# Earlier transposes of the mLSTM half of y, a finer-grained start of the output projection, and later per-head square sums

A Trainium2 kernel in raw Bass, reviewed for correctness before it was run.

## The reference

~~~python
import jax, jax.numpy as jnp
from jax import lax
import numpy as np
D_MODEL = 2048
BATCH = 1
SEQ = 256
DEPTH = 1
GRID_W = 64
CTX_LEN = 256
F_WIDTH = D_MODEL // 2
F_GROUPS = 4
F_GW = F_WIDTH // F_GROUPS
M_HEADS = 8
M_WIDTH = D_MODEL // 2
M_DV = M_WIDTH // M_HEADS
M_DK = M_DV // 2
QK_WIDTH = 2 * M_HEADS * M_DK
N_GATES = 4 * M_HEADS
PROJ_WIDTH = F_WIDTH + QK_WIDTH + M_WIDTH + M_WIDTH + N_GATES
MIX_WIDTH = F_WIDTH + M_WIDTH
CHUNK = 64
CONV_K = 3
N_KEYS = 128
N_EXPERTS = N_KEYS * N_KEYS
PEER_HEADS = 8
PEER_TOPK = 16
PEER_QDIM = 256
PEER_BLOCK = 128
N_MOD = 6
EPS = 1e-6
kernel_name = 'hybrid_fnet_mlstm_peer_dit'
def rmsnorm(x, g):
    xf = x.astype(jnp.float32)
    y = xf * lax.rsqrt(jnp.mean(xf * xf, axis=-1, keepdims=True) + EPS)
    return (y * g.astype(jnp.float32)).astype(x.dtype)
def modulate(h, shift, scale):
    return h * (1 + scale) + shift
def split_proj(p, b_gate):
    o1 = F_WIDTH
    o2 = o1 + QK_WIDTH
    o3 = o2 + M_WIDTH
    o4 = o3 + M_WIDTH
    return p[..., :o1], p[..., o1:o2], p[..., o2:o3], p[..., o3:o4], p[..., o4:] + b_gate
def fourier_mix(u, g):
    B_, T, _ = u.shape
    uf = u.astype(jnp.float32).reshape(B_, T, F_GROUPS, F_GW)
    y = jnp.fft.fft2(uf, axes=(1, 3), norm='ortho').real
    return rmsnorm(y, g.reshape(F_GROUPS, F_GW)).reshape(B_, T, F_WIDTH).astype(u.dtype)
def conv_latent(u, w, rows):
    B_ = u.shape[0]
    img = u.reshape(B_, rows, GRID_W, QK_WIDTH)
    y = lax.conv_general_dilated(img, w[:, :, None, :].astype(u.dtype), (1, 1), 'SAME',
                                 dimension_numbers=('NHWC', 'HWIO', 'NHWC'),
                                 feature_group_count=QK_WIDTH)
    return y.reshape(u.shape)
def conv_context(u, w):
    y = lax.conv_general_dilated(u, w[CONV_K // 2][:, None, :].astype(u.dtype), (1,), 'SAME',
                                 dimension_numbers=('NWC', 'WIO', 'NWC'),
                                 feature_group_count=QK_WIDTH)
    return y
def mlstm_chunkwise(q, k, v, ig, lf, state):
    B_, H_, T, dk = q.shape
    dv = v.shape[-1]
    nc = T // CHUNK
    q = q.reshape(B_, H_, nc, CHUNK, dk)
    k = k.reshape(B_, H_, nc, CHUNK, dk)
    v = v.reshape(B_, H_, nc, CHUNK, dv)
    ig = ig.reshape(B_, H_, nc, CHUNK)
    lf = lf.reshape(B_, H_, nc, CHUNK)
    b = jnp.cumsum(lf, axis=-1)
    b_end = b[..., -1]
    a = b_end[..., None] - b + ig
    m_loc = jnp.max(a, axis=-1)
    kw = k * jnp.exp(a - m_loc[..., None])[..., None]
    C_chunk = jnp.einsum('bhcsk,bhcsv->bhckv', kw, v)
    n_chunk = jnp.sum(kw, axis=3)
    def step(carry, inp):
        C, n, m = carry
        Cc, ncnk, mc, be = inp
        m_new = jnp.maximum(be + m, mc)
        f_old = jnp.exp(be + m - m_new)
        f_new = jnp.exp(mc - m_new)
        C_new = f_old[..., None, None] * C + f_new[..., None, None] * Cc
        n_new = f_old[..., None] * n + f_new[..., None] * ncnk
        return (C_new, n_new, m_new), (C, n, m)
    xs = (jnp.moveaxis(C_chunk, 2, 0), jnp.moveaxis(n_chunk, 2, 0),
          jnp.moveaxis(m_loc, 2, 0), jnp.moveaxis(b_end, 2, 0))
    final, (C_prev, n_prev, m_prev) = lax.scan(step, state, xs)
    C_prev = jnp.moveaxis(C_prev, 0, 2)
    n_prev = jnp.moveaxis(n_prev, 0, 2)
    m_prev = jnp.moveaxis(m_prev, 0, 2)
    tri = jnp.tril(jnp.ones((CHUNK, CHUNK), dtype=bool))
    D = jnp.where(tri, b[..., :, None] - b[..., None, :] + ig[..., None, :], -jnp.inf)
    g = b + m_prev[..., None]
    m_j = jnp.maximum(g, jnp.max(D, axis=-1))
    S = jnp.einsum('bhcjk,bhcsk->bhcjs', q, k) * jnp.exp(D - m_j[..., None])
    inter = jnp.exp(g - m_j)
    num = inter[..., None] * jnp.einsum('bhcjk,bhckv->bhcjv', q, C_prev) + jnp.einsum('bhcjs,bhcsv->bhcjv', S, v)
    den = inter * jnp.einsum('bhcjk,bhck->bhcj', q, n_prev) + jnp.sum(S, axis=-1)
    h = num / jnp.maximum(jnp.abs(den), jnp.exp(-m_j))[..., None]
    return h.reshape(B_, H_, T, dv), final
def mlstm_mix(qk, v, o, gates, g, states):
    B_, T, _ = qk.shape
    heads = lambda t, d: t.astype(jnp.float32).reshape(B_, T, M_HEADS, d).transpose(0, 2, 1, 3)
    q = heads(qk[..., :QK_WIDTH // 2], M_DK)
    k = heads(qk[..., QK_WIDTH // 2:], M_DK) * (M_DK ** -0.5)
    vh = heads(v, M_DV)
    gt = gates.astype(jnp.float32).reshape(B_, T, 4, M_HEADS).transpose(2, 0, 3, 1)
    h_f, st_f = mlstm_chunkwise(q, k, vh, gt[0], jax.nn.log_sigmoid(gt[1]), states[0])
    rev = lambda t: jnp.flip(t, axis=2)
    h_b, st_b = mlstm_chunkwise(rev(q), rev(k), rev(vh), rev(gt[2]),
                                rev(jax.nn.log_sigmoid(gt[3])), states[1])
    h = (h_f + rev(h_b)).transpose(0, 2, 1, 3)
    h = rmsnorm(h, g.reshape(M_HEADS, M_DV)).reshape(B_, T, M_WIDTH)
    y = h * jax.nn.sigmoid(o.astype(jnp.float32))
    return y.astype(v.dtype), (st_f, st_b)
def peer(h, w_query, sub_keys, expert_u, expert_v):
    shape = h.shape
    blocks = h.reshape(-1, PEER_BLOCK, D_MODEL)
    def block(xb):
        q = (xb @ w_query).reshape(PEER_BLOCK, PEER_HEADS, 2, PEER_QDIM // 2)
        s = jnp.einsum('thpd,hpnd->thpn', q, sub_keys)
        sv, si = lax.top_k(s, PEER_TOPK)
        cand = (sv[:, :, 0, :, None] + sv[:, :, 1, None, :]).reshape(PEER_BLOCK, PEER_HEADS, PEER_TOPK * PEER_TOPK)
        cidx = (si[:, :, 0, :, None] * N_KEYS + si[:, :, 1, None, :]).reshape(PEER_BLOCK, PEER_HEADS, PEER_TOPK * PEER_TOPK)
        top_s, pos = lax.top_k(cand, PEER_TOPK)
        idx = jnp.take_along_axis(cidx, pos, axis=-1)
        gate = jax.nn.softmax(top_s.astype(jnp.float32), axis=-1)
        act = jax.nn.gelu(jnp.einsum('thkd,td->thk', expert_u[idx], xb).astype(jnp.float32))
        return jnp.einsum('thk,thkd->td', (gate * act).astype(xb.dtype), expert_v[idx])
    return lax.map(block, blocks).reshape(shape)
def setup_inputs(seed: int = 0) -> dict:
    key = jax.random.key(seed)
    ks = jax.random.split(key, 20)
    nrm = lambda k, shape, s: jax.random.normal(k, shape, jnp.float32) * s
    L, D = DEPTH, D_MODEL
    f_bias = jnp.linspace(3.0, 6.0, M_HEADS, dtype=jnp.float32)
    i_bias = jnp.zeros((M_HEADS,), jnp.float32)
    gate_base = jnp.concatenate([i_bias, f_bias, i_bias, f_bias])
    return {
        'x': nrm(ks[0], (BATCH, SEQ, D), 1.0),
        'c': nrm(ks[1], (BATCH, D), 1.0),
        'ctx': nrm(ks[2], (BATCH, CTX_LEN, D), 1.0),
        'c_ctx': nrm(ks[3], (D,), 1.0),
        'w_mod': nrm(ks[4], (L, D, N_MOD * D), 0.5 * D ** -0.5),
        'b_mod': nrm(ks[5], (L, N_MOD * D), 0.02),
        'g_norm_mix': 1.0 + nrm(ks[6], (L, D), 0.02),
        'g_norm_ffn': 1.0 + nrm(ks[7], (L, D), 0.02),
        'w_in': nrm(ks[8], (L, D, PROJ_WIDTH), D ** -0.5),
        'b_gate': gate_base + nrm(ks[9], (L, N_GATES), 0.1),
        'conv_qk': nrm(ks[10], (L, CONV_K, CONV_K, QK_WIDTH), 1.0 / CONV_K),
        'g_fourier': 1.0 + nrm(ks[11], (L, F_WIDTH), 0.02),
        'g_mlstm': 1.0 + nrm(ks[12], (L, M_WIDTH), 0.02),
        'w_out': nrm(ks[13], (L, MIX_WIDTH, D), MIX_WIDTH ** -0.5),
        'w_query': nrm(ks[14], (L, D, PEER_HEADS * PEER_QDIM), D ** -0.5),
        'sub_keys': nrm(ks[15], (L, PEER_HEADS, 2, N_KEYS, PEER_QDIM // 2), (PEER_QDIM // 2) ** -0.5),
        'expert_u': nrm(ks[16], (L, N_EXPERTS, D), D ** -0.5),
        'expert_v': nrm(ks[17], (L, N_EXPERTS, D), 1.0),
        'g_final': 1.0 + nrm(ks[18], (D,), 0.02),
    }
def reference(x, c, ctx, c_ctx, w_mod, b_mod, g_norm_mix, g_norm_ffn, w_in, b_gate, conv_qk,
              g_fourier, g_mlstm, w_out, w_query, sub_keys, expert_u, expert_v, g_final):
    B_, T, _ = x.shape
    rows = T // GRID_W
    zero = (jnp.zeros((B_, M_HEADS, M_DK, M_DV), jnp.float32),
            jnp.zeros((B_, M_HEADS, M_DK), jnp.float32),
            jnp.zeros((B_, M_HEADS), jnp.float32))
    for l in range(DEPTH):
        last = l == DEPTH - 1
        mod = jax.nn.silu(c) @ w_mod[l] + b_mod[l]
        mod_c = jax.nn.silu(c_ctx) @ w_mod[l] + b_mod[l]
        sh1, sc1, ga1, sh2, sc2, ga2 = jnp.split(mod[:, None, :], N_MOD, axis=-1)
        csh1, csc1, cga1, csh2, csc2, cga2 = jnp.split(mod_c, N_MOD)
        pc = modulate(rmsnorm(ctx, g_norm_mix[l]), csh1, csc1) @ w_in[l]
        four_c, qk_c, v_c, o_c, gates_c = split_proj(pc, b_gate[l])
        qk_c = jax.nn.silu(conv_context(qk_c, conv_qk[l]))
        y_mc, ctx_states = mlstm_mix(qk_c, v_c, o_c, gates_c, g_mlstm[l], (zero, zero))
        p = modulate(rmsnorm(x, g_norm_mix[l]), sh1, sc1) @ w_in[l]
        four, qk, v, o, gates = split_proj(p, b_gate[l])
        qk = jax.nn.silu(conv_latent(qk, conv_qk[l], rows))
        y_m, _ = mlstm_mix(qk, v, o, gates, g_mlstm[l], ctx_states)
        y = jnp.concatenate([fourier_mix(four, g_fourier[l]), y_m], axis=-1) @ w_out[l]
        x = x + ga1 * y
        h2 = modulate(rmsnorm(x, g_norm_ffn[l]), sh2, sc2)
        x = x + ga2 * peer(h2, w_query[l], sub_keys[l], expert_u[l], expert_v[l])
        if not last:
            yc = jnp.concatenate([fourier_mix(four_c, g_fourier[l]), y_mc], axis=-1) @ w_out[l]
            ctx = ctx + cga1 * yc
            hc2 = modulate(rmsnorm(ctx, g_norm_ffn[l]), csh2, csc2)
            ctx = ctx + cga2 * peer(hc2, w_query[l], sub_keys[l], expert_u[l], expert_v[l])
    return rmsnorm(x, g_final)
_drawn_inputs = setup_inputs
def setup_inputs(seed=0):
    import zlib
    import numpy as np
    out = dict(_drawn_inputs(seed))
    spreads = {}
    factors = {'g_norm_mix': 3.939,
     'g_fourier': 46.945,
     'g_mlstm': 74.277,
     'g_final': 23.292,
     'g_norm_ffn': 12.7}
    for name, (base, spread) in spreads.items():
        noise = np.random.default_rng([zlib.crc32(name.encode()), seed]).standard_normal(out[name].shape)
        drawn = base * np.exp(spread * noise) if base else spread * noise
        out[name] = __import__('jax').numpy.asarray(drawn.astype(out[name].dtype))
    for name, factor in factors.items():
        out[name] = (out[name] * factor).astype(out[name].dtype)
    return out
~~~

## The kernel before

This version passed the check below.

Parts that the change does not touch are left out, as marked.

~~~python
from contextlib import ExitStack
import numpy as np
import concourse.bass as bass
from concourse import mybir
from concourse.alu_op_type import AluOpType as ALU
F32 = mybir.dt.float32
U32 = mybir.dt.uint32
ACT = mybir.ActivationFunctionType
AX_X = mybir.AxisListType.X
P = 128
D = 2048
KB = D // P
T = 256
TB = T // P
GRID_W = 64
ROWS = T // GRID_W
CH = 512
KH = KB // 2
FW = D // 2
FG = 4
GW = FW // FG
MH = 8
DV = 128
DK = 64
EPS = 1e-6
PH = 8
NK = 128
TOPK = 16
FAR = -1e30
LOWEST = -3e38
HALF = T // 2 + 1
SINES = T // 2 - 1
SCORE_BANKS = ((0, 1), (2, 7))
FN_BANKS = ((5, 6), (0, 1))
ROW_SUM_BEHIND = [20, 31]
SPREAD_ORDER = (0, 1, 2, 3)
RANKS = TB * PH * TOPK
BLOCK_RANKS = PH * TOPK
EARLY_SLOTS = (4, 7, 8, 6) * 5
MIDDLE_SLOTS = (2, 3, 0, 1, 4, 7, 8, 6)
LATE_SLOTS = (2, 3, 0, 1, 4, 6, 5)
FIRST_SLOTS = EARLY_SLOTS + 2 * MIDDLE_SLOTS
LEAD = 40
FIRST_V = 9
LAG = 4
U_SLOTS, V_SLOTS = 9, 7
CLOSING = 24
SOFT_FIRST = 3
SOFT_AT = {16: 3, 36: 4, 60: 5} | {g * TOPK + 3: g + 1 for g in range(5, TB * PH - 1)}
NORM_AT = {52: 3, 64: 4, 77: 5} | {g * TOPK + TOPK // 2: g + 1 for g in range(5, TB * PH - 1)}
Y_BLOCKS = [*range(KB // 2, KB), *range(KB // 2)]
Y_BANKS = (0, 1, 3, 4, 0, 1, 3, 4, 4, 5, 6, 3, 4, 5, 6, 3)
Y_BEFORE = (None, None, None, None, 0, 1, 2, 3, 7, None, None, 6, 8, 9, 10, 11)
HALVES = (1, 0)
KEY_BANKS = (0, 1, 4, 5)
H2T_BANKS = ((4, 5, 6, 7), (4, 5, 4, 5))
PICK_STEPS = 24
C_ID = 0
C_DFT = C_ID + P
C_MASK = C_DFT + 2 * CH
C_IOTA = C_MASK + 2 * P
C_ONE = C_IOTA + 16
C_EPS = C_ONE + 32
C_ZERO = C_EPS + 1
C_SEL = C_ZERO + P
C_GATE = C_SEL + 2
C_ALL = C_GATE + 104
V_C = 0
V_B = 32
V_G = 64
V_CONV = 80
V_ALL = V_CONV + 72
W_IN_CHUNKS = [3, 2, 4, 5, 6, 7, 0, 1]
GATE_ROWS = [0, 64, 32, 96]
NG = 104
MODB = 16
MODB_SCAN, MODB_LATE = 8, 12
QUARTERS, MODA_K = 4, KB // 4
MODA_BANKS = (0, 5)
X_BANK = 6
# ... lines 81 to 85 left out
U_BEFORE = [max((p for p in range(r) if u_slot(p) == u_slot(r)), default=None) for r in range(RANKS)]
U_LOADS = [sum(u_slot(p) == u_slot(r) for p in range(r + 1)) for r in range(RANKS)]
# ... lines 88 to 107 left out
def build(nc, x, c, ctx, c_ctx, w_mod, b_mod, g_norm_mix, g_norm_ffn, w_in, b_gate, conv_qk,
          g_fourier, g_mlstm, w_out, w_query, sub_keys, expert_u, expert_v, g_final, consts, out):
    with ExitStack() as stack:
        def sb(name, shape, dt=F32):
            return stack.enter_context(nc.sbuf_tensor(name, shape, dt))
        def sem(name):
            return stack.enter_context(nc.semaphore(name))
        ps = stack.enter_context(nc.psum_tensor("ps", [P, 8, CH], F32))
        ring = sb("ring", [P, 8, D])
        A = sb("A", [P, TB, D])
        B = sb("B", [P, TB, D])
        H = sb("H", [P, KB, CH])
        KT = sb("KT", [P, 4, 2 * T])
        QT = sb("QT", [P, 4, T])
        VX = sb("VX", [P, 4, MH, DV + 1])
        modrow = sb("modrow", [P, D])
        gy = sb("gy", [P, D])
        K = sb("K", [P, C_ALL])
# ... lines 126 to 147 left out
        W = [ringf[:, i * KH * CH:(i + 1) * KH * CH].rearrange("p (k n) -> p k n", k=KH)
             for i in range(4)]
        WA = [ringf[:, i * KH * CH:(i + 1) * KH * CH].rearrange("p (k n) -> p k n", k=MODA_K)
# ... lines 151 to 154 left out
        WO = [halves_of(W[1]), halves_of(W[0]),
# ... lines 156 to 162 left out
        WE = [KT[:], *(t.rearrange("p (k n) -> p k n", k=4) for t in (
# ... lines 164 to 178 left out
        g2 = VXf[:, 0:D]
        h2T = yT
        keys_raw = gy[:].rearrange("p (h n) -> p h n", h=2 * PH)
        keysT = modrow[:].rearrange("p (h n) -> p h n", h=2 * PH)
# ... lines 183 to 198 left out
        neg_dram = nc.dram_tensor("neg_rows", (2, MH, T), F32, kind="Internal").ap()
        mod_dram = nc.dram_tensor("mod_rows", (4, D), F32, kind="Internal").ap()
        names = """ym_ready picked pick_step ld_id ld_const ld_we ld_c ld_rows ld_x ld_ctx ld_wg ld_bg ld_gy ld_bm
        ld_x2 ld_gffn st_mod ld_ga1 ld_sc2 ld_sh2 ld_ga2 ld_keys ld_gfin bg_zero silu_c vec_psum vec_ready vecz_zero vecz_ready moda_free
        modcol_psum mod_ready ssq std rstd xn_ready xT_psum ht_act ht_dve w_free m_free row_sum
        row_free proj_free gate_parts_psum gate_parts_ready gates_psum abs_ready ln_ready thr_in st_neg thr_ready u_ready uT_psum
        uT_ready kconv qconv k_ready q_ready ones_v fn1_done fn1_free fn2_done fn2_free s_done
        diag_in exp_done p_done num_done num_free y_ready yT_psum yT_ready
        g2_ready hsq fn_sines fn_squares out_free x1_ready ssq2 std2 h2_ready h2T_psum h2T_ready keys_psum
        keys_ready q_free out_tb0 qtok_psum qtok_ready qT_psum qT_ready score_psum score_ready u_free pair_free
        diag_ready exp_ready soft_ready bank_done ssq3 std3 final_ready stored dve act""".split()
        S = {n: sem(n) for n in names}
# ... lines 211 to 237 left out
        def _(sp):
# ... lines 239 to 260 left out
            blocks = [(B, ctx, "ld_ctx", 0), (B, ctx, "ld_ctx", 1), (A, x, "ld_x", 0), (A, x, "ld_x", 1)]
            for n, (tile, src, loaded, b) in enumerate(blocks, 2):
                sp.dma_start(tile[:, b, :], src[0, b * P:(b + 1) * P, :]).then_inc(S[loaded], 16)
                if n < 4:
                    load_moda(n)
            load_early(0)
            for q in range(1, QUARTERS):
                for part in range(4):
                    load_moda(4 * q + part)
                load_early(q)
            for i, n in enumerate(W_IN_CHUNKS[1:], 1):
                for kh in range(2):
                    sp.wait_ge(S["w_free"], 16 + 2 * i + kh - 1 if i > 1 else 13 + kh)
                    load(kh, wi, kh, bass.ds(n * CH, CH))
            sp.wait_ge(S["w_free"], 32)
            for piece in range(8):
                n, kh = piece // 2, HALVES[piece % 2]
                if piece == 2:
                    sp.wait_ge(S["num_done"], 4 * MH)
                if piece >= 3:
                    sp.wait_ge(S["w_free"], 32 + piece - 2)
# ... lines 282 to 293 left out
            for n in range(1, 4):
                for i, kh in enumerate(HALVES):
                    sp.wait_ge(S["w_free"], 36 + 2 * n + i + 1)
                    load_query(n, kh)
# ... lines 298 to 305 left out
        def _(pool):
# ... lines 307 to 310 left out
            gates0 = 8 * CH
            pool.dma_start(wg[:], w_in[0][:, gates0:gates0 + 4 * MH].rearrange(
                "(k p) n -> p k n", p=P)).then_inc(S["ld_wg"], 16)
            for g, r in enumerate(GATE_ROWS):
                pool.dma_start(bg[r:r + MH, :], b_gate[0:1, g * MH:(g + 1) * MH].rearrange(
                    "a n -> n a")).then_inc(S["ld_bg"], 16)
            for j in range(4):
# ... lines 318 to 341 left out
            def spread(r, dst, loaded):
                store_row(r)
                pool.wait_ge(S["st_mod"], 16 * (SPREAD_ORDER.index(r) + 1))
                pool.dma_start(dst, mod_dram[r:r + 1, :].to_broadcast([P, D])
                               ).then_inc(S[loaded], 16)
            pool.wait_ge(S["row_free"], 2)
            pool.wait_ge(S["w_free"], 32)
            spread(0, ga1, "ld_ga1")
            pool.wait_ge(S["num_done"], 4 * MH)
            pool.dma_start(B[:, 0, :], x[0, 0:P, :]).then_inc(S["ld_x2"], 16)
            pool.wait_ge(S["fn2_done"], FG)
            spread(1, sh2, "ld_sh2")
            load_from(MODB_LATE, MODB_LATE + 1)
            pool.wait_ge(S["ym_ready"], 1)
            pool.dma_start(B[:, 1, :], x[0, P:2 * P, :]).then_inc(S["ld_x2"], 16)
            pool.dma_start(g2, g_norm_ffn.to_broadcast([P, D])).then_inc(S["ld_gffn"], 16)
            pool.wait_ge(S["row_free"], 3)
            spread(2, sc2, "ld_sc2")
            load_from(MODB_LATE + 1, MODB)
# ... lines 361 to 363 left out
            pool.wait_ge(S["g2_ready"], 1)
            pool.wait_ge(S["row_free"], 4)
            store_row(3)
            pool.wait_ge(S["keys_psum"], 16)
# ... lines 368 to 414 left out
        def _(act):
# ... lines 416 to 419 left out
            def sines_out(g):
# ... lines 421 to 423 left out
                bank = channel_bank(g)
                nc_a.copy(sines[:, g % 2], bank[:, :, HALF:T])
                nc_a.copy(A[:, :, g * GW:g * GW + HALF:HALF - 1], bank[:, :, 0:HALF:HALF - 1]
                          ).then_inc(S["fn_sines"], 1)
            def squares(g):
                act.wait_ge(S["fn2_free"], g + 1)
                for b in range(TB):
                    ins = nc_a.activation(fn_junk[:, ((g % 2) * 2 + b) * GW:((g % 2) * 2 + b + 1) * GW],
                                          A[:, b, g * GW:(g + 1) * GW], ACT.Square,
                                          accum_out=st[:, 8 + b * FG + g:9 + b * FG + g])
                ins.then_inc(S["fn_squares"], 1)
            act.dma_start(rows[0:KB, 0:P], c[0].rearrange("(k p) -> k p", p=P)).then_inc(S["ld_c"], 16)
# ... lines 436 to 445 left out
            act.wait_ge(S["ld_const"], 16)
            for i, (tile, loaded) in enumerate(((B, "ld_ctx"), (A, "ld_x"))):
                act.wait_ge(S[loaded], 32)
                for b in range(TB):
# ... lines 450 to 463 left out
            act.wait_ge(S["gate_parts_psum"], 1)
            nc_a.copy(gate_parts, ps[:, 0, :]).then_inc(S["gate_parts_ready"], 1)
            act.wait_ge(S["ld_bg"], 64)
            act.wait_ge(S["gates_psum"], 1)
            nc_a.activation(gsb[:], ps[0:NG, 0, :], ACT.Identity, bias=bg[:]
                            ).then_inc(S["proj_free"], 1)
            group = 1
            for i, n in enumerate(W_IN_CHUNKS[:4]):
                act.wait_ge(S["w_free"], 16 + 2 * (i + 1))
                for j in range(4):
# ... lines 474 to 478 left out
                    else:
                        h0 = (n - 4) * 4
                        dst = VX[:, j, h0:h0 + 4, 0:DV]
                        src = bank.rearrange("p (h d) -> p h d", h=4)
                    nc_a.copy(dst, src).then_inc(S["proj_free"], 1)
                    group += 1
                if n == 2:
# ... lines 486 to 489 left out
            for b in range(4):
                ins = nc_a.activation(VX[:, b, :, DV:DV + 1], K[:, C_ONE:C_ONE + MH].unsqueeze(2),
                                      ACT.Copy)
            ins.then_inc(S["ones_v"], 1)
# ... lines 494 to 500 left out
            for d in range(2):
                act.dma_start(neg_dram[d], negm[32 * d:32 * d + MH, :]).then_inc(S["st_neg"], 16)
            nc_a.activation(t2[:, T:2 * T], t2[:, T:2 * T], ACT.Exp, scale=-1.0
                            ).then_inc(S["thr_ready"], 1)
# ... lines 505 to 510 left out
            act.wait_ge(S["uT_ready"], 1)
            for h in range(MH):
                if 1 <= h <= 4:
                    act.wait_ge(S["exp_done"], 2 * h)
                    load_maxima(h + 3)
                if h % 2 == 1:
# ... lines 517 to 520 left out
                    for b in range(TB):
                        if n >= 6:
                            ins = nc_a.activation(A[:, b, col:col + CH], ps[:, 5 + b, :], ACT.Sigmoid)
                        else:
                            ins = nc_a.copy(A[:, b, col:col + CH], ps[:, 5 + b, :])
                        ins.then_inc(S["proj_free"], 1)
                act.wait_ge(S["diag_in"], 2 * (h + 1))
                for d in range(2):
                    r = 32 * d + h
                    w = wexp[:, d]
                    m_row = mb[:, h % 4, d]
                    for b in range(2):
                        nc_a.activation(w[:, b, :], m_row, ACT.Exp, bias=uT[:, b, r:r + 1])
                    off, cols = (2, slice(P, T)) if d == 0 else (3, slice(0, P))
                    nc_a.activation(w[:, off, cols], m_row[:, cols], ACT.Exp,
                                    bias=uT[:, off, r:r + 1])
                    for b in range(2):
                        ins = nc_a.activation(w[:, 2 + b, b * P:(b + 1) * P],
                                              w[:, 2 + b, b * P:(b + 1) * P], ACT.Exp)
                    ins.then_inc(S["exp_done"], 1)
            for g in range(FG):
                act.wait_ge(S["fn1_done"], g + 1)
                if g >= 2:
                    act.wait_ge(S["fn2_done"], g - 1)
                for b in range(2):
                    src = ps[:, FN_BANKS[g % 2][b], :]
                    to = pts[:, g % 2, b]
                    cos, sin = src[:, 0:HALF], src[:, HALF:2 * HALF]
                    nc_a.mul(to[:, 0:HALF], cos, 1.0 / T)
                    nc_a.mul(to[:, HALF:T], cos[:, T - HALF:0:-1], 1.0 / T)
                    nc_a.mul(to[:, T:T + HALF], sin, -1.0 / T)
                    nc_a.mul(to[:, T + HALF:2 * T], sin[:, T - HALF:0:-1], 1.0 / T
                             ).then_inc(S["fn1_free"], 1)
                if g == 1:
                    act.wait_ge(S["hsq"], 1)
                    nc_a.activation(st[:, 40:56], st[:, 16:32], ACT.Sqrt, bias=eps, scale=1.0 / DV
                                    ).then_inc(S["std"], 1)
                if g >= 2:
                    squares(g - 2)
                if g >= 1:
                    sines_out(g - 1)
            squares(FG - 2)
            sines_out(FG - 1)
            squares(FG - 1)
            act.wait_ge(S["fn_squares"], FG)
            nc_a.activation(st[:, 32:40], st[:, 8:16], ACT.Sqrt, bias=eps, scale=1.0 / GW
                            ).then_inc(S["std"], 1)
            for i, k in enumerate(Y_BLOCKS):
                act.wait_ge(S["yT_psum"], i + 1)
                nc_a.copy(yT[:, k, :], ps[:, Y_BANKS[i], 0:T]).then_inc(S["yT_ready"], 1)
            def square_x1(n, b):
                act.wait_ge(S["x1_ready"], TB * n + b + 1)
                cols = slice(n * CH, (n + 1) * CH)
                nc_a.activation(A[:, b, cols], B[:, b, cols], ACT.Square,
                                accum_out=st[:, 16 + 4 * b + n:17 + 4 * b + n]
                                ).then_inc(S["ssq2"], 1)
            def std_x1(b):
                act.wait_ge(S["ssq2"], 7 + b)
                link(nc_a.activation(st[:, 48 + 4 * b:52 + 4 * b], st[:, 16 + 4 * b:20 + 4 * b],
                                     ACT.Identity, scale=1.0 / D, accum_out=st[:, b:b + 1]))
                nc_a.activation(st[:, 2 + b:3 + b], st[:, b:b + 1], ACT.Sqrt, bias=eps
                                ).then_inc(S["std2"], 1)
            def h2T_out(b, i):
                act.wait_ge(S["h2T_psum"], 4 * b + i + 1)
                nc_a.copy(h2T[:, 4 * i:4 * i + 4, b * P:(b + 1) * P],
                          ps[:, H2T_BANKS[b][i], :].rearrange("p (k t) -> p k t", k=4)
                          ).then_inc(S["h2T_ready"], 1)
            for n in range(3):
                for b in range(TB):
                    square_x1(n, b)
            square_x1(3, 0)
            std_x1(0)
            act.wait_ge(S["st_mod"], 16 * 4)
            for i in range(4):
                act.wait_ge(S["keys_psum"], 4 * (i + 1))
                nc_a.copy(keysT[:, 4 * i:4 * i + 4, :],
                          ps[:, KEY_BANKS[i], :].rearrange("p (h n) -> p h n", h=4)
                          ).then_inc(S["keys_ready"], 1)
            for i in range(4):
                h2T_out(0, i)
            square_x1(3, 1)
            std_x1(1)
            def qtok_out(b, h):
                act.wait_ge(S["qtok_psum"], 2 * b + h + 1)
                nc_a.copy(qtok[:, h, :], ps[:, h, 0:T]).then_inc(S["qtok_ready"], 1)
            def qT_out(b, h):
                act.wait_ge(S["qT_psum"], 2 * b + h + 1)
                nc_a.copy(qh[:, 0, 2 * h:2 * h + 2, b * P:(b + 1) * P],
                          ps[:, 2 + h, 0:T].rearrange("p (i t) -> p i t", i=2)
                          ).then_inc(S["qT_ready"], 1)
            def head_scores_out(b, h):
                act.wait_ge(S["score_psum"], 2 * b + h + 1)
                o = b * 2 * PH * NK + h * 2 * NK
                nc_a.copy(sc[:, o:o + 2 * NK], ps[:, 6 + h, 0:2 * NK]).then_inc(S["score_ready"], 1)
            qtok_out(0, 0)
            h2T_out(1, 0)
# ... lines 617 to 633 left out
            for n in range(1, 4):
                act.wait_ge(S["w_free"], 40 + 2 * (n + 1))
                for i in range(2):
                    nc_a.copy(qh[:, n % 2, 2 * i:2 * i + 2, :],
                              ps[:, 2 * (n % 2) + i, :].rearrange("p (j t) -> p j t", j=2)
                              ).then_inc(S["q_free"], 1)
                for b in range(TB):
                    act.wait_ge(S["score_psum"], 2 + TB * n + b + 1)
                    o = b * 2 * PH * NK + n * CH
                    nc_a.copy(sc[:, o:o + CH], ps[:, 4 + 2 * (n % 2) + b, :]
                              ).then_inc(S["score_ready"], 1)
            for g in range(SOFT_FIRST):
# ... lines 646 to 677 left out
        def _(pe):
# ... lines 679 to 689 left out
            def partial_mod(q, part):
                if part == 0 and q >= 1:
                    pe.wait_ge(S["moda_free"], q)
                pe.wait_ge(a_ld[part], 32 * (q + 1))
                for k in range(MODA_K):
                    kk, g = part * MODA_K + k, 32 * k
                    for a, bank in enumerate(MODA_BANKS):
                        ins = mm(ps[g:g + 32, bank, :], vecz[:, kk, :],
                                 WA[part][:, k, a * CH:(a + 1) * CH],
# ... lines 699 to 767 left out
            def sum_row(r):
                pe.wait_ge(S["m_free"], 8 * (r + 1))
                if r >= 1:
                    pe.wait_ge(S["row_free"], r)
                for j in range(4):
                    ins = mm(ps[32 * j:32 * j + 32, 7, :], ones32, acc[:, j, :], start=True, stop=True)
                ins.then_inc(S["row_sum"], 1)
            def project(i, kh, banks):
                n = W_IN_CHUNKS[i]
                pe.wait_ge(w_ld[kh], 16 * i)
                for j, number in enumerate(banks):
                    if kh == 0 and i < 4 and 4 * i + j + 1 >= 7:
                        pe.wait_ge(S["proj_free"], 4 * i + j + 1 - 6)
                    bank = ps[:, number, :]
# ... lines 782 to 792 left out
                    if (i, kh, j) == (1, 0, 0):
                        sum_gates()
                    if (step := 8 * i + 4 * kh + j) in ROW_SUM_BEHIND and i < 4:
                        sum_row(ROW_SUM_BEHIND.index(step))
            gate_parts_of_projection()
# ... lines 798 to 814 left out
            def scores_of_pair(pair):
                if pair >= 1:
                    pe.wait_ge(S["p_done"], 4 * pair)
                for b in range(4):
                    for odd in range(2):
# ... lines 820 to 823 left out
                ins.then_inc(S["s_done"], 1)
            def values(h):
                for d in range(2):
                    pe.wait_ge(S["p_done"], 2 * h + d + 1)
                    if h >= 1:
                        pe.wait_ge(S["num_free"], 2 * (h - 1) + d + 1)
                    for j in range(2):
                        blocks = [0, 1] + ([2] if j == 0 else [2, 3]) if d == 0 else \
                            [0, 1] + ([2, 3] if j == 0 else [3])
                        for i, b in enumerate(blocks):
                            ins = mm(ps[:, 3 + d, j * 256:j * 256 + DV + 1],
                                     wexp[:, d, b, j * P:(j + 1) * P], VX[:, b, h, :],
                                     start=i == 0, stop=i == len(blocks) - 1)
                        ins.then_inc(S["num_done"], 1)
            pe.wait_ge(S["proj_free"], 17)
            for h in range(MH):
                if h % 2 == 0:
                    pe.wait_ge(S["proj_free"], 17 + h)
                project(4 + h // 2, h % 2, (5, 6))
                if h == 0:
                    columns_of_u()
                else:
                    values(h - 1)
                if h == 0:
                    pe.wait_ge(S["row_free"], 2)
                if h % 2 == 0:
                    scores_of_pair(h // 2)
            def positions(g):
                if g >= 2:
                    pe.wait_ge(S["fn1_free"], 2 * (g - 1))
                for b in range(2):
                    for t in range(TB):
                        ins = mm(ps[:, FN_BANKS[g % 2][b], 0:2 * HALF],
                                 A[:, t, g * GW + b * P:g * GW + (b + 1) * P], dft_half[:, t],
                                 start=t == 0, stop=t == TB - 1)
                ins.then_inc(S["fn1_done"], 1)
            def channels(g):
                pe.wait_ge(S["fn1_free"], 2 * (g + 1))
                if g >= 2:
                    pe.wait_ge(S["fn2_free"], g - 1)
                for t in range(TB):
                    for part, first, n in ((0, 0, HALF), (1, 1, SINES)):
                        o = t * T + part * HALF
                        for b in range(2):
                            ins = mm(ps[:, (2, 7)[g % 2], o:o + n],
                                     pts[:, g % 2, b, part * T + t * P:part * T + (t + 1) * P],
                                     dft[:, b, part * T + first:part * T + first + n],
                                     start=b == 0, stop=b == 1)
                ins.then_inc(S["fn2_done"], 1)
            pe.wait_ge(S["proj_free"], 25)
            positions(0)
            pe.wait_ge(S["p_done"], 2 * (MH - 1))
            positions(1)
            pe.wait_ge(S["p_done"], 2 * MH)
            values(MH - 1)
            pe.wait_ge(S["row_free"], 2)
            for g in range(FG):
                if 2 <= g + 1 < FG:
                    positions(g + 1)
                channels(g)
            pe.wait_ge(S["ym_ready"], 1)
            pe.wait_ge(S["num_free"], 2 * MH)
            def transpose_y(i):
                if Y_BEFORE[i] is not None:
                    pe.wait_ge(S["yT_ready"], Y_BEFORE[i] + 1)
                for b in range(TB):
                    k = Y_BLOCKS[i]
                    ins = tr(ps[:, Y_BANKS[i], b * P:(b + 1) * P], A[:, b, k * P:(k + 1) * P], ident)
                ins.then_inc(S["yT_psum"], 1)
            def project_out(n, part, blocks=range(TB)):
                kh = HALVES[part]
                if part == 0 and n >= 2:
                    for b in range(TB):
                        pe.wait_ge(S["out_free"], TB * (n - 2) + b + 1)
                piece = 2 * n + part
                pe.wait_ge(o_ld[piece % 3], 32 * (piece // 3 + 1))
                for b in blocks:
                    for k in range(KH):
                        kk = kh * KH + k
                        ins = mm(ps[:, 2 * (n % 2) + b, :], yT[:, kk, b * P:(b + 1) * P],
                                 WO[piece % 3][k // 4][:, k % 4, :], start=part == 0 and k == 0,
                                 stop=part == 1 and k == KH - 1)
                if TB - 1 in blocks:
                    ins.then_inc(S["w_free"], 1)
                return ins
            for i in range(KB // 2):
                transpose_y(i)
            pe.wait_ge(S["yT_ready"], KB // 2)
            project_out(0, 0)
            sum_row(2)
            pe.wait_ge(S["y_ready"], 1)
            for i in range(KB // 2, KB):
                transpose_y(i)
            pe.wait_ge(S["yT_ready"], KB)
            for n in range(3):
                if n >= 1:
                    project_out(n, 0)
                project_out(n, 1)
            project_out(3, 0, (0,))
            project_out(3, 1, (0,)).then_inc(S["out_tb0"], 1)
            sum_row(3)
            pe.wait_ge(S["ld_keys"], 16)
            pe.wait_ge(S["out_free"], 6)
            for i in range(2 * PH):
                tr(ps[:, KEY_BANKS[i // 4], (i % 4) * P:(i % 4 + 1) * P], keys_raw[:, i, :], ident
                   ).then_inc(S["keys_psum"], 1)
            project_out(3, 0, (1,))
            project_out(3, 1, (1,))
            def transpose_h2(b, i):
                if i % 2 == 0:
                    pe.wait_ge(S["h2_ready"], 2 * b + i // 2 + 1)
                if b == 1 and i >= 2:
                    pe.wait_ge(S["h2T_ready"], 4 + i - 1)
                for k in range(4 * i, 4 * i + 4):
                    ins = tr(ps[:, H2T_BANKS[b][i], (k % 4) * P:(k % 4 + 1) * P],
                             A[:, b, k * P:(k + 1) * P], ident)
                ins.then_inc(S["h2T_psum"], 1)
            pe.wait_ge(S["row_free"], 4)
            pe.wait_ge(S["keys_ready"], 4)
            for i in range(4):
                transpose_h2(0, i)
            pe.wait_ge(S["h2T_ready"], 4)
            def query_head(b, h, first, last):
                for step in range(first, last):
# ... lines 948 to 950 left out
                    if k == 0:
                        pe.wait_ge(q_ld[kh], 16)
                        if part == 0 and b == 1:
                            pe.wait_ge(S["qtok_ready"], h + 1)
                    ins = mm(ps[:, h, 0:T], h2T[:, kk, b * P:(b + 1) * P],
# ... lines 956 to 996 left out
            for n in range(1, 4):
                if n == 3:
                    pe.wait_ge(S["q_free"], 2)
                for part, kh in enumerate(HALVES):
                    if n == 2:
                        pe.wait_ge(q_ld[kh], 32)
# ... lines 1003 to 1005 left out
                    for j in range(4):
                        for k in range(KH):
                            kk = kh * KH + k
                            ins = mm(ps[:, 2 * (n % 2) + j // 2, (j % 2) * T:(j % 2 + 1) * T],
                                     wq[:, k, j * P:(j + 1) * P], h2T[:, kk, :],
                                     start=part == 0 and k == 0 and j % 2 == 0,
                                     stop=part == 1 and k == KH - 1, skip_group_check=True)
                    ins.then_inc(S["w_free"], 1)
                pe.wait_ge(S["q_free"], 2 * n)
# ... lines 1015 to 1038 left out
        def _(dve):
            v = nc.vector
            link = chain(dve, "dve")
            def modb_half(m, kh):
                dve.wait_ge(m_ld[kh], 16 * (m + 1))
                if m >= 4 and m % 4 == 0 and kh == 0:
                    dve.wait_ge(S["row_sum"], m // 4)
                for k in range(KH):
# ... lines 1047 to 1078 left out
            def collect_mod(q):
                dve.wait_ge(S["w_free"], 4 * q + 4)
                for a, bank in enumerate(MODA_BANKS):
                    o = a * D + q * CH
                    ins = v.tensor_copy(moda[:, o:o + CH], ps[:, bank, :])
# ... lines 1084 to 1114 left out
            def row_out(r):
                dve.wait_ge(S["row_sum"], r + 1)
                row = modrow[:, r * CH:(r + 1) * CH]
                v.tensor_tensor(row, ps[:, 7, :], row, ALU.add).then_inc(S["row_free"], 1)
            def conv_k(j):
                taps = vec[:, V_CONV + 9 * (4 + j):V_CONV + 9 * (5 + j)]
# ... lines 1121 to 1152 left out
            def scans():
                dve.wait_ge(S["ln_ready"], 1)
                link(v.tensor_tensor(t1[:], t1[:], t2[:], ALU.subtract))
                link(v.memset(t2[:], 0.0))
                one = lambda r, n: K[r:r + MH, C_ONE:C_ONE + 1].to_broadcast([MH, n])
                c_rev = slice(T - 1, None, -1)
                l_rev = slice(2 * T - 1, T - 1, -1)
# ... lines 1160 to 1212 left out
            def weigh(h):
                dve.wait_ge(S["s_done"], h // 2 + 1)
                for d in range(2):
# ... lines 1216 to 1221 left out
                    for a, z in parts:
                        bank = SCORE_BANKS[h % 2][a // 512]
                        ins = v.scalar_tensor_tensor(
                            out=w[:, a:z], in0=ps[:, bank, a % 512:(z - 1) % 512 + 1],
                            scalar=DK ** -0.5, in1=w[:, a:z], op0=ALU.mult, op1=ALU.mult)
                    ins.then_inc(S["p_done"], 1)
            def flat2(ap):
                return ap.rearrange("p s j -> p (s j)")
            def divide(h):
                for d in range(2):
# ... lines 1232 to 1241 left out
                    for j in range(2):
                        o = hm[:, j, h * DV:(h + 1) * DV]
                        s = small[:, 4 + 2 * d + j:5 + 2 * d + j]
                        if d == 0:
                            ins = v.tensor_scalar(o, num[:, j, 0:DV], s, None, ALU.mult)
                        else:
                            ins = v.scalar_tensor_tensor(out=o, in0=num[:, j, 0:DV], scalar=s, in1=o,
                                                         op0=ALU.mult, op1=ALU.add)
                    ins.then_inc(S["num_free"], 1)
                    dve.wait_ge(S["num_free"], 2 * h + d + 1)
            def squares_of_head(h):
                part = hm[:, :, h * DV:(h + 1) * DV]
                link(v.tensor_tensor(hsq_work, part, part, ALU.mult))
                ins = v.reduce_sum(hsq_sums[:, :, h], hsq_work, AX_X)
                if h == MH - 1:
                    ins.then_inc(S["hsq"], 1)
                else:
                    link(ins)
            def channel_sums(g):
                dve.wait_ge(S["fn_sines"], g + 1)
                cosines = ps[:, (2, 7)[g % 2], :].rearrange("p (b n) -> p b n", b=TB)[:, :, 1:HALF - 1]
                c0 = g * GW
                v.tensor_tensor(A[:, :, c0 + 1:c0 + HALF - 1], cosines, sines[:, g % 2], ALU.add)
                v.tensor_tensor(A[:, :, c0 + GW - 1:c0 + HALF - 1:-1], cosines, sines[:, g % 2],
                                ALU.subtract).then_inc(S["fn2_free"], 1)
            def weigh_gate(part):
                n = 6 + part
                dve.wait_ge(S["proj_free"], 17 + 2 * (W_IN_CHUNKS.index(n) - 3))
                dve.wait_ge(S["ld_gy"], 32)
                cols = slice(FW + part * CH, FW + (part + 1) * CH)
                for b in range(TB):
                    ins = v.tensor_tensor(A[:, b, cols], A[:, b, cols], gy[:, cols], ALU.mult)
                link(ins)
            diagonals(0)
            for h in range(MH):
                weigh(h)
                if h < MH - 1:
                    modb_half(MODB_SCAN + h // 2, h % 2)
                    diagonals(h + 1)
                divide(h)
                squares_of_head(h)
                if h in (3, 5):
                    weigh_gate(h // 2 - 1)
            def weigh_outputs(b):
                for h in range(MH):
                    a = A[:, b, FW + h * DV:FW + (h + 1) * DV]
                    ins = v.scalar_tensor_tensor(out=a, in0=hm[:, b, h * DV:(h + 1) * DV],
                                                 scalar=st[:, 40 + b * MH + h:41 + b * MH + h], in1=a,
                                                 op0=ALU.mult, op1=ALU.mult)
                return ins
            channel_sums(0)
            dve.wait_ge(S["std"], 3)
            link(v.reciprocal(st[:, 40:56], st[:, 40:56]))
            weigh_outputs(0)
            channel_sums(1)
            weigh_outputs(1).then_inc(S["ym_ready"], 1)
            channel_sums(2)
            channel_sums(3)
            modb_half(MODB_LATE - 1, 1)
            dve.wait_ge(S["std"], 4)
            link(v.reciprocal(st[:, 32:40], st[:, 32:40]))
            for b in range(TB):
                for g in range(FG):
                    a = A[:, b, g * GW:(g + 1) * GW]
                    ins = v.scalar_tensor_tensor(
                        out=a, in0=a, scalar=st[:, 32 + b * FG + g:33 + b * FG + g],
                        in1=gy[:, g * GW:(g + 1) * GW], op0=ALU.mult, op1=ALU.mult)
            ins.then_inc(S["y_ready"], 1)
            row_out(2)
            dve.wait_ge(S["ld_x2"], 32)
            dve.wait_ge(S["ld_ga1"], 16)
            def add_mixed(n, b):
                o = B[:, b, n * CH:(n + 1) * CH]
                s = xtmp[:, b * CH:(b + 1) * CH]
                v.tensor_tensor(s, ps[:, 2 * (n % 2) + b, :], ga1[:, n * CH:(n + 1) * CH],
                                ALU.mult).then_inc(S["out_free"], 1)
                dve.wait_ge(S["out_free"], 2 * n + b + 1)
                v.tensor_tensor(o, o, s, ALU.add).then_inc(S["x1_ready"], 1)
            for n in range(4):
                modb(MODB_LATE + n)
                if n < 3:
                    dve.wait_ge(S["w_free"], 32 + 2 * n + 2)
                    for b in range(TB):
                        add_mixed(n, b)
# ... lines 1326 to 1350 left out
            def pick(g, n):
                step = steps(n)
                def top16(values, indices, src, scratch):
                    dve.nop(nofuse=True)
                    step(v.max(values[:, 0:8], src))
                    dve.nop(nofuse=True)
                    v.max_index(indices[:, 0:8], values[:, 0:8], src)
                    step(v.match_replace(scratch, values[:, 0:8], src, LOWEST))
                    dve.nop(nofuse=True)
                    step(v.max(values[:, 8:16], scratch))
                    dve.nop(nofuse=True)
                    return v.max_index(indices[:, 8:16], values[:, 8:16], scratch)
                grid = [P, TOPK, TOPK]
                sq = lambda t: t.rearrange("p (a c) -> p a c", a=TOPK)
# ... lines 1365 to 1446 left out
INPUTS = ["x", "c", "ctx", "c_ctx", "w_mod", "b_mod", "g_norm_mix", "g_norm_ffn", "w_in", "b_gate",
          "conv_qk", "g_fourier", "g_mlstm", "w_out", "w_query", "sub_keys", "expert_u", "expert_v",
          "g_final"]
def kernel(**inputs):
# ... lines 1451 to 1455 left out
    args = [nc.dram_tensor(n, a.shape, mybir.dt.from_np(a.dtype), kind="ExternalInput").ap()
            for n, a in arrays.items()]
    out = nc.dram_tensor("out_x", (1, T, D), F32, kind="ExternalOutput").ap()
# ... lines 1459 to 1462 left out
~~~

## The change

The change shortens the tail between the mLSTM heads and the output projection. The eight transposes of the mLSTM half of y move ahead of the last Fourier group's `channels(3)`, and ScalarE copies them out before that group's squares and sines. The first piece of the projection then consumes the blocks of `yT` one by one as they become ready, instead of waiting for all eight. On VectorE each head's sum of squares moves behind the next head's `weigh`, so that TensorE gets its weights sooner.

~~~diff
--- before.py
+++ after.py
@@ -558,17 +558,21 @@
                 if g >= 2:
                     squares(g - 2)
                 if g >= 1:
                     sines_out(g - 1)
+            def yT_out(i):
+                act.wait_ge(S["yT_psum"], i + 1)
+                nc_a.copy(yT[:, Y_BLOCKS[i], :], ps[:, Y_BANKS[i], 0:T]).then_inc(S["yT_ready"], 1)
+            for i in range(KB // 2):
+                yT_out(i)
             squares(FG - 2)
             sines_out(FG - 1)
             squares(FG - 1)
             act.wait_ge(S["fn_squares"], FG)
             nc_a.activation(st[:, 32:40], st[:, 8:16], ACT.Sqrt, bias=eps, scale=1.0 / GW
                             ).then_inc(S["std"], 1)
-            for i, k in enumerate(Y_BLOCKS):
-                act.wait_ge(S["yT_psum"], i + 1)
-                nc_a.copy(yT[:, k, :], ps[:, Y_BANKS[i], 0:T]).then_inc(S["yT_ready"], 1)
+            for i in range(KB // 2, KB):
+                yT_out(i)
             def square_x1(n, b):
                 act.wait_ge(S["x1_ready"], TB * n + b + 1)
                 cols = slice(n * CH, (n + 1) * CH)
                 nc_a.activation(A[:, b, cols], B[:, b, cols], ACT.Square,
@@ -870,27 +874,31 @@
                                      dft[:, b, part * T + first:part * T + first + n],
                                      start=b == 0, stop=b == 1)
                 ins.then_inc(S["fn2_done"], 1)
             pe.wait_ge(S["proj_free"], 25)
-            positions(0)
-            pe.wait_ge(S["p_done"], 2 * (MH - 1))
-            positions(1)
-            pe.wait_ge(S["p_done"], 2 * MH)
-            values(MH - 1)
-            pe.wait_ge(S["row_free"], 2)
-            for g in range(FG):
-                if 2 <= g + 1 < FG:
-                    positions(g + 1)
-                channels(g)
-            pe.wait_ge(S["ym_ready"], 1)
-            pe.wait_ge(S["num_free"], 2 * MH)
             def transpose_y(i):
                 if Y_BEFORE[i] is not None:
                     pe.wait_ge(S["yT_ready"], Y_BEFORE[i] + 1)
                 for b in range(TB):
                     k = Y_BLOCKS[i]
                     ins = tr(ps[:, Y_BANKS[i], b * P:(b + 1) * P], A[:, b, k * P:(k + 1) * P], ident)
                 ins.then_inc(S["yT_psum"], 1)
+            positions(0)
+            pe.wait_ge(S["p_done"], 2 * (MH - 1))
+            positions(1)
+            values(MH - 1)
+            pe.wait_ge(S["row_free"], 2)
+            channels(0)
+            positions(2)
+            channels(1)
+            positions(3)
+            channels(2)
+            pe.wait_ge(S["ym_ready"], 1)
+            pe.wait_ge(S["num_free"], 2 * MH)
+            pe.wait_ge(S["fn1_free"], 2 * FG)
+            for i in range(KB // 2):
+                transpose_y(i)
+            channels(3)
             def project_out(n, part, blocks=range(TB)):
                 kh = HALVES[part]
                 if part == 0 and n >= 2:
                     for b in range(TB):
@@ -899,17 +907,16 @@
                 pe.wait_ge(o_ld[piece % 3], 32 * (piece // 3 + 1))
                 for b in blocks:
                     for k in range(KH):
                         kk = kh * KH + k
+                        if n == 0 and part == 0 and b == 0:
+                            pe.wait_ge(S["yT_ready"], k + 1)
                         ins = mm(ps[:, 2 * (n % 2) + b, :], yT[:, kk, b * P:(b + 1) * P],
                                  WO[piece % 3][k // 4][:, k % 4, :], start=part == 0 and k == 0,
                                  stop=part == 1 and k == KH - 1)
                 if TB - 1 in blocks:
                     ins.then_inc(S["w_free"], 1)
                 return ins
-            for i in range(KB // 2):
-                transpose_y(i)
-            pe.wait_ge(S["yT_ready"], KB // 2)
             project_out(0, 0)
             sum_row(2)
             pe.wait_ge(S["y_ready"], 1)
             for i in range(KB // 2, KB):
@@ -1274,13 +1281,14 @@
                 link(ins)
             diagonals(0)
             for h in range(MH):
                 weigh(h)
+                if h >= 1:
+                    squares_of_head(h - 1)
                 if h < MH - 1:
                     modb_half(MODB_SCAN + h // 2, h % 2)
                     diagonals(h + 1)
                 divide(h)
-                squares_of_head(h)
                 if h in (3, 5):
                     weigh_gate(h // 2 - 1)
             def weigh_outputs(b):
                 for h in range(MH):
@@ -1288,8 +1296,9 @@
                     ins = v.scalar_tensor_tensor(out=a, in0=hm[:, b, h * DV:(h + 1) * DV],
                                                  scalar=st[:, 40 + b * MH + h:41 + b * MH + h], in1=a,
                                                  op0=ALU.mult, op1=ALU.mult)
                 return ins
+            squares_of_head(MH - 1)
             channel_sums(0)
             dve.wait_ge(S["std"], 3)
             link(v.reciprocal(st[:, 40:56], st[:, 40:56]))
             weigh_outputs(0)
~~~

## The check

The check is the build for the chip, then a run in the instruction-level simulator with its race detector on. The run must end, and the outputs must be finite and agree with the reference within bounds. The ways it can end:

A. it passes
B. a data race: two accesses to the same memory (SBUF, PSUM or DRAM) that nothing orders, a PSUM bank conflict among them
C. a semaphore race: a wait that different increments can meet, or an increment or clear that is not ordered with a wait and can change what the wait sees
D. deadlock or hang: instructions wait on each other for ever, whether the build finds the cycle, the simulator stops, or the run times out
E. NaN or inf turns up in an output or on the way
F. wrong values: finite, but they differ from the reference by more than the check allows
G. a read of memory that was never written or still holds another tile's data, or an access out of bounds
H. the build refuses the kernel: no space, an operand or instruction that the hardware rules do not allow, or a check of the builder such as low-precision accumulation
I. the chip stops the program with an error

## The review, before the run

**Deadlock.** The new TensorE order is `channels(2)`, then the waits `ym_ready` 1, `num_free` 16 and `fn1_free` 8, then transposes 0 to 7, then `channels(3)`.
- `ym_ready` needs `channel_sums(0)`, `channel_sums(1)` and `std` 3. These need `fn_sines` 2 and `hsq`, both produced without `channels(3)`.
- ScalarE at g=3 needs `fn1_done` 4 and `fn2_done` 3, which are issued before the transposes.
- `yT_out(0..7)` needs only `yT_psum`, and `squares(2)` needs `fn2_free` 3 from `channel_sums(2)`.
- The pool's `fn2_done` 4 wait now comes after `ym_ready` in time, but nothing needed for `ym_ready` depends on it. There is no cycle.

**Removed `p_done` 16 wait.** `values(7)` waits for 15 and then 16 itself, so `channels(0)` into bank 2 still follows head 7's `weigh`. `positions(1)` into banks 0 and 1 needs only 14. Safe.

**Transposes into banks 0, 1, 3, 4.** Banks 0 and 1 last held `positions(3)`, which ScalarE read before `fn1_free` 8. That wait was added. Banks 3 and 4 are covered by `num_free` 16. Transposes 4 to 7 wait for `yT_ready` 1 to 4 through `Y_BEFORE`. Safe.

**Bank 7.** `channels(3)` waits for `fn2_free` 2. `sum_row(2)` waits for `m_free` 24, and the 24th half is `modb_half(MODB_LATE - 1, 1)`, which follows `channel_sums(3)`. Safe.

**VectorE reorder.** `divide` ends each direction with a wait on `num_free`, so the later `squares_of_head(h - 1)` reads finished `hm`. The product and the sums are linked. Head 7 still raises `hsq` once. `std` still counts to 3 and then 4.

**SBUF.** The transposes read A columns from FW up, complete at `ym_ready`, while group 3 writes only columns below FW. `yT` blocks 8 to 15 are now written before the last `squares` and `sines_out`. The layout of `yT`, `fn_junk` and `sines` is not shown, so a small doubt stays there.

**Start of the projection: least trust.** The old code had `pe.wait_ge(S["yT_ready"], KB // 2)` before `project_out(0, 0)`. It is replaced by `pe.wait_ge(S["yT_ready"], k + 1)` for b = 0.

For the SBUF operand this is right: `HALVES[0]` is 1, so kk = 8 + k = `Y_BLOCKS[k]`. The old wait also protected the PSUM destination. The first matmul writes `ps[:, 2 * (n % 2) + b, :]`, which is all of bank 0. `Y_BANKS[4]` is also 0, so bank 0 still holds transpose 4 until ScalarE's `yT_out(4)` reads `ps[:, 0, 0:T]` and raises `yT_ready` to 5.

What TensorE has waited for before that matmul:
- `yT_ready` 4, from transpose 7;
- `fn1_free` 8 and `fn2_free` 2, from `channels(3)`;
- `o_ld[0]` 32, a weight load that is not tied to these copies;
- `yT_ready` 1, for k = 0.

None implies the fifth copy. The matmuls for k = 0 to 3 may write bank 0 with only four copies known to be done, and the wait for 5 comes only at k = 4.

`channels(3)` gives ScalarE time, so values would probably come out right in a typical schedule, but that is delay and not ordering. The PSUM page of the Trainium skill says a TensorE write and a ScalarE read of one bank and quadrant must be kept apart by synchronisation; the hardware does not arbitrate. For b = 1, bank 1 is safe, because TensorE has then waited for 8.

The second half is safe: transposes 8 to 15 use banks 4, 5, 6 and 3 with the waits of `Y_BEFORE`, and `yT_ready` KB precedes `project_out(0, 1)`.

**Numerics.** The accumulation order and operands are unchanged.

Chances: A 0.08, B 0.83, C 0.01, D 0.02, E 0.01, F 0.03, G 0.01, H 0.01, I 0.00.

Forecast: B

## The result

The version failed with a data race.

~~~text
PsumBankConflict: PSUM bank conflict (core 0): PE WRITE(ps) and the earlier Activation READ(ps) both use PSUM bank 0, partitions 0-31, and nothing orders them: the earlier instruction is Activation instruction #207 and engine PE is only synchronized with Activation instructions through #206. Two engines may not access one 2048-byte PSUM bank within the same 32-partition quadrant at the same time, reads included and whether or not their bytes overlap (here partitions 0-127 on Activation and 0-127 on PE): the bank is one single-ported RAM per partition and the hardware does not arbitrate. On trn2 the NEFF runs to completion and NRT reports TRAINIUM_NC_ERROR_TYPE_PSUM_COLLISION (NRT_EXEC_COMPLETED_WITH_ERR, code 1004), a colliding read can return corrupted data and a colliding Activation or DVE write is mostly dropped; measured for every pairing of a PE write, an Activation read or write and a DVE read or write in one block, clean across quadrants and across banks. Order the two with a semaphore wait, or put them on different banks. (neuron-cc's scheduler fences such pairs, in a pass concourse does not run; Tile serializes the accesses to each PSUM bank.)
Prior Instruction I-2662 : ACT TensorCopy wait:S[yT_psum]>=5 out=[dt.float32@H_set+3072:[[8192, 128], [1, 256]]] in=[dt.float32@ps_set:[[4096, 128], [1, 256]]]  update:S[yT_ready]++1
Current Instruction I-5675 :  PE Matmult wait:S[yT_ready]>=1 out=[dt.float32@ps_set:[[4096, 128], [1, 512]]] in=[dt.float32@ring_set+4096:[[16384, 128], [1, 512]], dt.float32@H_set+2048:[[8192, 128], [1, 128]]] start_tensor_calc=True stop_tensor_calc=False tile_size=(128, 128) tile_position=(0, 0) 
~~~

## The repair

A later version passed the same check. Against the failing version:

~~~diff
--- before.py
+++ after.py
@@ -43,19 +43,19 @@
 LEAD = 40
 FIRST_V = 9
 LAG = 4
 U_SLOTS, V_SLOTS = 9, 7
 CLOSING = 24
 SOFT_FIRST = 3
 SOFT_AT = {16: 3, 36: 4, 60: 5} | {g * TOPK + 3: g + 1 for g in range(5, TB * PH - 1)}
 NORM_AT = {52: 3, 64: 4, 77: 5} | {g * TOPK + TOPK // 2: g + 1 for g in range(5, TB * PH - 1)}
 Y_BLOCKS = [*range(KB // 2, KB), *range(KB // 2)]
-Y_BANKS = (0, 1, 3, 4, 0, 1, 3, 4, 4, 5, 6, 3, 4, 5, 6, 3)
+Y_BANKS = (3, 4, 5, 6, 3, 4, 5, 6, 4, 5, 6, 3, 4, 5, 6, 3)
 Y_BEFORE = (None, None, None, None, 0, 1, 2, 3, 7, None, None, 6, 8, 9, 10, 11)
 HALVES = (1, 0)
 KEY_BANKS = (0, 1, 4, 5)
 H2T_BANKS = ((4, 5, 6, 7), (4, 5, 4, 5))
 PICK_STEPS = 24
 C_ID = 0
 C_DFT = C_ID + P
 C_MASK = C_DFT + 2 * CH
 C_IOTA = C_MASK + 2 * P
~~~

## Why

**The fault.** The change removes a wait that did two jobs and replaces it with waits that do only one of them in full. The old code put `pe.wait_ge(S["yT_ready"], KB // 2)`, a wait for 8, between the first eight transposes and `project_out(0, 0)`. That held back the reads of `yT`. It also held back the writes to the PSUM banks that the transposes had used.

The new line is `pe.wait_ge(S["yT_ready"], k + 1)` for `b == 0`. It covers the operand: `HALVES[0]` is 1, so kk = 8 + k, and `Y_BLOCKS[k]` is also 8 + k. The destination is `ps[:, 2 * (n % 2) + b, :]`, which for n = 0 and b = 0 is all of bank 0 from the first k onward.

In the failing version `Y_BANKS` begins `(0, 1, 3, 4, 0, 1, 3, 4, ...`, so transposes 0 and 4 both land in bank 0. The copy that empties the second is `yT_out(4)`, and it raises `yT_ready` to 5. Before the first matmul TensorE has waited for these:
- `yT_ready` 4, in transpose 7, because `Y_BEFORE[7]` is 3;
- `fn1_free` 8 and `fn2_free` 2, which say nothing about `yT_out(4)`;
- a weight load, and `yT_ready` 1 for k = 0.

So four copies are known to be done. The wait for 5 comes at k = 4, after the matmuls for k = 0 to 3 have been issued into bank 0.

**The message.** The ScalarE instruction waits for `yT_psum` 5, reads bank 0 and writes `H_set+3072`. With T = 256 elements per block, 3072 / 256 = 12, which is `Y_BLOCKS[4]`, so this is `yT_out(4)`. The matmul waits for `yT_ready>=1`, reads `H_set+2048` (2048 / 256 = 8) and writes 512 columns of bank 0. That is k = 0, b = 0. Its weights at `ring_set+4096` match the start of `W[1]`, the first entry of `WO`. Being "only synchronized with Activation instructions through #206" fits the highest count awaited, that of the fourth copy, with #207 the fifth.

The conflict is more than a shared bank. The copy reads columns 0 to 255 and the matmul overwrites columns 0 to 511.

**The repair.** Its one changed line makes the first eight entries of `Y_BANKS` `3, 4, 5, 6, 3, 4, 5, 6`. No transpose of y uses bank 0 or 1 any more, so the finer waits need to guard only the operand. The last earlier use of banks 0 and 1 is `positions(3)`, whose reads end before `fn1_free` 8, which TensorE awaits ahead of the transposes. This cures the fault; it does not merely silence the check.

The new banks are covered by waits already in place. Banks 3 and 4 are freed by `num_free` 16. Banks 5 and 6 last held `positions(2)`, also within `fn1_free` 8. `Y_BEFORE` stays valid, because transposes 4 to 7 still reuse the banks of 0 to 3. Transpose 8 waits for `yT_ready` 8, which covers 9 and 10 as well.

Moving the entries off bank 1 was not needed for this race, since `b == 1` starts only after the wait for 8. A wait for `yT_ready` 5 before the first matmul would also order the pair (not run), at the cost of a later start.

**Unrelated lines.** The repaired version keeps the transposes before `channels(3)`, the split of the `yT` copies, the dropped `p_done` wait and the moved `squares_of_head`, and it passes.

**Not settled.** No run shows whether the two instructions actually overlap in time or whether any output value was wrong.

## On a chip

It could do harm. The PSUM page of the Trainium skill says that a TensorE write and a ScalarE read of one bank and quadrant in flight together raise `PSUM_COLLISION`, and that the read can return wrong data. After transpose 4 TensorE still issues three transposes and `channels(3)`, so the copy may usually have finished, and nothing shown settles whether the overlap would occur.

## The review in hindsight

The review was right, and it named the same pair as the tool. The deciding step was to ask what else the removed wait guarded: "The old wait also protected the PSUM destination." It then set the bank written by the first matmul against `Y_BANKS[4]` and listed waits that TensorE had made between transpose 4 and that matmul, finding 4 where 5 was needed.

It also kept delay apart from ordering. It allowed that `channels(3)` gives ScalarE time, yet did not count that as a guard, which is why it chose B rather than A or F.

Its clearance of bank 1 for `b == 1` rests on the wait for 8 reached by k = 7, and that holds. Its remaining doubt, the layout of `yT`, `fn_junk` and `sines`, is not borne out: the repair leaves those accesses alone and passes.

## What to carry to other kernels

When one wait for a whole batch is split into a wait per item, list everything the old wait ordered, the destination's previous readers as well as the operand's writers. For a matmul, compare the bank it writes with every bank whose evacuation shares that semaphore, and check that a count awaited before its first write reaches the last copy out of that bank. Work in between on the same engine is delay, not ordering, unless it waits for that reader. Giving the output banks that the earlier stage does not use can remove the dependency without giving up the finer waits, but the last users of every bank newly assigned must then be checked too.
